# A change to a kernel

A Trainium2 kernel in Tile. Each change is traced through the code before it is run; then its result is given, and at the end why.

## The inputs

From the reference program:

~~~python
D_MODEL = 1024
BATCH = 1
SEQ = 2048
DEPTH = 1
CHUNK = 64
GROUP_W = 512
N_GROUPS = 3
D_MIX = N_GROUPS * GROUP_W
H_A = 4
DH_A = GROUP_W // H_A
CONV_K = 4
POOL_WINDOWS = (2, 4, 8, 16)
N_POOL = len(POOL_WINDOWS)
DC_B = GROUP_W // N_POOL
H_C = 4
DH_C = GROUP_W // H_C
N_MEM = 256
EPS = 1e-6
_SIZES = (2 * GROUP_W, GROUP_W, GROUP_W, GROUP_W, 2 * H_A, GROUP_W, GROUP_W, GROUP_W, GROUP_W)
N_IN = sum(_SIZES)
_OFFS = tuple(int(v) for v in np.cumsum(_SIZES)[:-1])
kernel_name = "hybrid_mlstm_pool_memattn_block"
_drawn_inputs = setup_inputs
def setup_inputs(seed: int = 0) -> dict:
    key = jax.random.key(seed)
    ks = jax.random.split(key, 16)
    nrm = jax.random.normal
    f32 = jnp.float32
    x = nrm(ks[0], (BATCH, SEQ, D_MODEL), f32)
    mem = nrm(ks[1], (BATCH, N_MEM, D_MODEL), f32)
    norm_g = 1.0 + 0.1 * nrm(ks[2], (DEPTH, D_MODEL), f32)
    w_in = nrm(ks[3], (DEPTH, D_MODEL, N_IN), f32) * D_MODEL ** -0.5
    b_i = 0.1 * nrm(ks[4], (DEPTH, H_A), f32)
    b_f = jnp.linspace(3.0, 6.0, H_A, dtype=f32)[None, :] + 0.1 * nrm(ks[5], (DEPTH, H_A), f32)
    b_gates = jnp.concatenate([b_i, b_f], axis=-1)
    conv_w = nrm(ks[6], (DEPTH, CONV_K, 2 * GROUP_W), f32) * CONV_K ** -0.5
    conv_b = 0.02 * nrm(ks[7], (DEPTH, 2 * GROUP_W), f32)
    mlstm_norm_g = 1.0 + 0.1 * nrm(ks[8], (DEPTH, GROUP_W), f32)
    pool_w = nrm(ks[9], (DEPTH, N_POOL, DC_B, DC_B), f32) * DC_B ** -0.5
    pool_scale = 1.0 + 0.1 * nrm(ks[10], (DEPTH, GROUP_W), f32)
    mem_norm_g = 1.0 + 0.1 * nrm(ks[11], (DEPTH, D_MODEL), f32)
    w_mem_kv = nrm(ks[12], (DEPTH, D_MODEL, 2 * GROUP_W), f32) * D_MODEL ** -0.5
    w_out = nrm(ks[13], (DEPTH, D_MIX, D_MODEL), f32) * D_MIX ** -0.5
    final_norm_g = 1.0 + 0.1 * nrm(ks[14], (D_MODEL,), f32)
    return {"x": x, "mem": mem, "norm_g": norm_g, "w_in": w_in, "b_gates": b_gates,
            "conv_w": conv_w, "conv_b": conv_b, "mlstm_norm_g": mlstm_norm_g,
            "pool_w": pool_w, "pool_scale": pool_scale, "mem_norm_g": mem_norm_g,
            "w_mem_kv": w_mem_kv, "w_out": w_out, "final_norm_g": final_norm_g}
def setup_inputs(seed=0):
    import zlib
    import numpy as np
    out = dict(_drawn_inputs(seed))
    spreads = {}
    factors = {'conv_b': 24.902, 'mem_norm_g': 8.0, 'mlstm_norm_g': 4.166, 'pool_scale': 4.37}
    for name, (base, spread) in spreads.items():
        noise = np.random.default_rng([zlib.crc32(name.encode()), seed]).standard_normal(out[name].shape)
        drawn = base * np.exp(spread * noise) if base else spread * noise
        out[name] = __import__('jax').numpy.asarray(drawn.astype(out[name].dtype))
    for name, factor in factors.items():
        out[name] = (out[name] * factor).astype(out[name].dtype)
    return out
~~~

## The kernel

This version passes the check below. Parts that the changes do not touch are left out, as marked.

~~~python
import math
from contextlib import ExitStack
import numpy as np
import concourse.bacc as bacc
import concourse.bass as bass
import concourse.tile as tile
from concourse import mybir
from concourse.bass_utils import run_bass_kernel_spmd
from concourse.masks import make_identity
F32 = mybir.dt.float32
F32R = mybir.dt.float32r
AF = mybir.ActivationFunctionType
ALU = mybir.AluOpType
AX = mybir.AxisListType
P = 128
SEQ = 2048
D = 1024
KD = D // P
NB = 4
BW = SEQ // NB
NT = SEQ // P
H = 4
GW = 512
NMEM = 256
MT = NMEM // P
KO = 3 * GW // P
WINS = (2, 4, 8, 16)
EPS = 1e-6
TOKW = (256, 256, 256, 256, 256, 264)
BIG = 1e30
SC = 1.0 / math.sqrt(P)
C_NG, C_MG, C_CW, C_CB, C_OG, C_RAT, NCOL = 0, 8, 16, 48, 56, 64, 128
def hybrid_block(tc, xT, xn, memT, wch, wtok, wtokg, wkm, wvm, wo, pw, cols, bg, gf, out):
    nc = tc.nc
    V, A, G, T = nc.vector, nc.scalar, nc.gpsimd, nc.tensor
    dma = nc.sync.dma_start
    NC_ = NT * H
    def r32(t):
        return t.bitcast(F32)
    now = [0]
    due = []
    def later(n, fn):
        due.append((now[0] + n, fn))
    def tick():
        now[0] += 1
        ready = [f for t, f in due if t <= now[0]]
        due[:] = [(t, f) for t, f in due if t > now[0]]
        for f in ready:
            f()
    def flush():
        while due:
            tick()
    def pool(name, bufs=1, side="left"):
        cm = tc.tile_pool(name=name, bufs=bufs, side=side, reuse_waits="tile")
        return cm, cm.__enter__()
    def close(cm):
        cm.__exit__(None, None, None)
    with ExitStack() as outer:
        cp = outer.enter_context(tc.tile_pool(name="cp", bufs=1))
        dp = outer.enter_context(tc.tile_pool(name="dp", bufs=1, space=bass.MemoryType.DRAM))
        ps = outer.enter_context(tc.tile_pool(name="ps", bufs=2, space=bass.MemoryType.PSUM))
# ... lines 62 to 68 stand in the diff
        mask = const([P, P], "mask")
        mhalf = const([P, 4], "mhalf")
        bgb = const([P, 8], "bgb")
        rt = const([P, NT], "rt")
        rm = const([P, MT], "rm")
        gat = const([P, NT, 8], "gat")
        tcols = const([P, 3, NC_], "tcols")
        decay = const([P, NC_], "decay")
        halo = const([P, 8, 4], "halo")
        d_qk = [dp.tile([P, 4, 8, P], F32, name=f"d_qk{b}", tag=f"d_qk{b}") for b in range(NB)]
        d_y = [dp.tile([P, 4, 8, P], F32, name=f"d_y{b}", tag=f"d_y{b}") for b in range(NB)]
# ... lines 80 to 86 stand in the diff
        make_identity(nc, ident)
        G.memset(mask, 0.0)
# ... lines 89 to 116 stand in the diff
            T.matmul(po, al, bh, start=False, stop=last)
        def rsqrt_mean(dst, src, w, n):
            ms = small([P, 16], "ms")
            V.tensor_scalar(ms[:, :w], src, 1.0 / n, EPS, ALU.mult, ALU.add)
            G.tensor_tensor(dst, ms[:, :w], mhalf[:, :w], ALU.pow)
        def sum_rows(acc, w):
            pr = bank([P, 4], "aux")
            for i in range(w):
                T.matmul(pr[:, i:i + 1], acc[:, i * P:(i + 1) * P], ones[:, 0:1], start=True, stop=True)
            return pr
        def diag(src_cols, w):
            dg = misc([P, 4, P], "dg")
            for i in range(w):
                V.tensor_scalar(dg[:, i], ident, src_cols[:, i:i + 1], None, ALU.mult)
            return dg
        def bcast_rows(dst, dg, w):
            pb = bank([P, 4, P], "aux")
            T.matmul(pb[:, :w], ones, dg[:, :w], start=True, stop=True)
            A.activation(dst, pb[:, :w].rearrange("p a b -> p (a b)"), AF.Copy)
        wshape = [P, KD, P]
# ... lines 137 to 143 stand in the diff
                proj_k(pp, W, b, k)
                if k == 3:
                    tick()
# ... lines 147 to 193 stand in the diff
                if k == 2 and prev is not None:
# ... lines 195 to 217 stand in the diff
        vml = kp.tile([P, MT, GW], F32R, name="vml", tag="k3")
        dma(bgb, bg.partition_broadcast(P))
        def tev(name, w=256):
            return misc([P, w], name, tag="tev", bufs=2)
        mh, ml = [], []
        pvm = [bank([P, GW], "pt") for _ in range(MT)]
        def mem_load():
            macc = tev("macc")
            for i in range(4):
                mh.append(misc([P, 2, NMEM], f"mh{i}", F32R))
                ml.append(misc([P, 2, NMEM], f"ml{i}", F32R))
                raw = misc([P, 2, NMEM], "mraw")
                dma(raw, memT[2 * i:2 * i + 2].rearrange("k p m -> p k m"))
                for q in range(2):
                    k = 2 * i + q
                    g = col[:, C_MG + k:C_MG + k + 1]
                    A.activation(mh[i][:, q], raw[:, q], AF.Copy, scale=g)
                    V.scalar_tensor_tensor(ml[i][:, q], raw[:, q], g, r32(mh[i][:, q]), ALU.mult, ALU.subtract)
                    if k == 0:
                        V.tensor_tensor(macc, raw[:, q], raw[:, q], ALU.mult)
                    else:
                        V.tensor_tensor(raw[:, q], raw[:, q], raw[:, q], ALU.mult)
                        V.tensor_tensor(macc, macc, raw[:, q], ALU.add)
            def norm():
                rsqrt_mean(rm, sum_rows(macc, MT)[:, :MT], MT, D)
                dg = diag(rm, MT)
                later(2, lambda: bcast_rows(rmb, dg, MT))
            later(1, norm)
        def mem_k(h):
            W = load_w(wkm[h], wshape, V)
            def go():
                pp = bank([P, NMEM], "aux")
# ... lines 250 to 256 left out
        def mem_v(q):
            W = load_w(wvm[q], [P, 2, GW], V)
            def go():
                for i in range(MT):
                    for kk in range(2):
                        k = 2 * q + kk
                        sl = slice(i * P, (i + 1) * P)
# ... lines 264 to 271 left out
        def gate_stats():
# ... lines 273 to 294 left out
            def s1():
                for dst, t in ((igT, igc), (lfT, lf)):
                    pt = bank([NC_, P], "aux")
# ... lines 298 to 302 left out
            def s2():
                pt = bank([1, 2, NC_], "aux")
                T.matmul(pt[:, 0], bT[:, P - 1:P], ident[:NC_, :NC_], start=True, stop=True)
                T.matmul(pt[:, 1], cm[:, P - 1:P], ident[:NC_, :NC_], start=True, stop=True)
                V.tensor_copy(rows[:, 0:2], pt)
                V.tensor_tensor(gm, gm, bL, ALU.add)
                V.memset(mp_[:, 0:H], 0.0)
                for h in range(H):
                    s = lambda r: r.rearrange("p (c h) -> p h c", h=H)[:, h]
                    V.tensor_tensor_scan(s(mn), s(bL), s(gm), 0.0, ALU.add, ALU.max)
                V.tensor_copy(mp_[:, H:], mn[:, :NC_ - H])
                V.tensor_tensor(dc, bL, mp_, ALU.add)
                V.tensor_tensor(dc, dc, mn, ALU.subtract)
            def s3():
                pt = bank([P, NC_], "aux")
                T.matmul(pt, ones[0:1], dc, start=True, stop=True)
                A.activation(decay, pt, AF.Exp)
                pt = bank([NC_, 1], "aux")
                T.matmul(pt, mp_, ones[0:1, 0:1], start=True, stop=True)
                V.tensor_copy(mpc[:NC_], pt)
                V.tensor_scalar(Am, cm, mpc[:NC_], None, ALU.max)
                A.activation(Em, Am, AF.Exp, scale=-1.0, bias=mpc[:NC_])
                V.tensor_scalar(nal[:NC_], Am[:, P - 1:P], -1.0, None, ALU.mult)
                A.activation(wT, aT, AF.Exp, bias=nal[:NC_])
                V.tensor_tensor(fl, Am, bT, ALU.add)
                A.activation(fl, fl, AF.Exp, scale=-1.0)
                V.tensor_scalar(fl, fl, math.sqrt(P), None, ALU.mult)
                dma(d_a, Am)
                dma(d_e, Em)
            def s4():
                pt = bank([P, 3, NC_], "aux")
                for i, t in enumerate((aT, wT, fl)):
                    T.transpose(pt[:, i], t, ident[:NC_, :NC_])
# ... lines 336 to 379 stand in the diff
                zs.append(z)
                tick()
            return zs
        def emit_y(slot, b, pp, z):
# ... lines 384 to 424 stand in the diff
            qh = misc([P, BW], "qh", F32R)
            ql = misc([P, BW], "ql", F32R)
            A.activation(qh, q, AF.Copy)
            V.tensor_tensor(ql, q, r32(qh), ALU.subtract)
            pes, pts, tt = [], [], []
            def scores(half):
                pS = bank([P, 2, NMEM], "aux")
                for i in range(2):
                    sl = slice((2 * half + i) * P, (2 * half + i + 1) * P)
                    mm3(pS[:, i], qh[:, sl], ql[:, sl], kmh[:, h], kml[:, h], True, True)
                nm = small([P, 2], "nmx")
                V.tensor_reduce(nm, pS, AX.X, ALU.max)
                V.tensor_scalar(nm, nm, -SC, None, ALU.mult)
                pe = misc([P, 2, NMEM], "pe")
                sm = small([P, 2], "smx")
                for i in range(2):
                    A.activation(pe[:, i], pS[:, i], AF.Exp, scale=SC, bias=nm[:, i:i + 1], accum_out=sm[:, i:i + 1])
                V.reciprocal(sm, sm)
                for i in range(2):
                    V.tensor_scalar(pe[:, i], pe[:, i], sm[:, i:i + 1], None, ALU.mult)
                pes.append(pe)
            def transposes(half):
                if half == 0:
                    pts.extend(bank([P, BW], "pt") for _ in range(MT))
                for m in range(MT):
                    for i in range(2):
                        o = (2 * half + i) * P
                        T.transpose(pts[m][:, o:o + P], pes[half][:, i, m * P:(m + 1) * P], ident)
                if half == 1:
                    for m in range(MT):
                        th = misc([P, BW], "th", F32R)
                        tl = misc([P, BW], "tl", F32R)
                        A.activation(th, pts[m], AF.Copy)
# ... lines 458 to 464 stand in the diff
                emit_y(4 + h, b, po, z)
            later(1, lambda: scores(0))
            later(2, lambda: scores(1))
# ... lines 468 to 537 stand in the diff
            dma(qk, d_qk[b][:, cc])
            Ab = st([P, H, P], "Ab")
            dma(Ab, d_a[hs].partition_broadcast(P))
# ... lines 541 to 546 stand in the diff
            dma(gz.rearrange("p a h d -> p (a h d)"), d_tok[c][:, GW:3 * GW])
            loaded[c] = qk, Ab, Eb, vt, gz
        def cell(c):
            qk, Ab, Eb, vt, gz = loaded.pop(c)
            hs = slice(c * H, (c + 1) * H)
            G.tensor_tensor(Ab, Ab, mask.unsqueeze(1).to_broadcast([P, H, P]), ALU.add)
            Dm = st([P, H, P], "Dm")
            for h in range(H):
                A.activation(Dm[:, h], Ab[:, h], AF.Exp, scale=-1.0, bias=aS[:, c * H + h:c * H + h + 1])
# ... lines 556 to 562 stand in the diff
                pS = bank([P, H, P], "aux")
                for h in range(H):
                    T.matmul(pS[:, h], qk[:, H + h], qk[:, h], start=True, stop=True)
                V.tensor_tensor(Dm, pS, Dm, ALU.mult)
            def s_kt():
                pK = bank([P, H, P], "aux")
                for h in range(H):
                    T.transpose(pK[:, h], qk[:, H + h], ident)
                V.tensor_tensor(kw, pK, wS[:, hs].unsqueeze(2).to_broadcast([P, H, P]), ALU.mult)
            def s_num(half):
                pN.append(bank([P, 2, 256], "pt"))
                for i in range(2):
                    h = 2 * half + i
                    if c > 0:
                        T.matmul(pN[half][:, i, 0:P + 1], Eb[:, h], Co[:, h], start=True, stop=False)
                    T.matmul(pN[half][:, i, 0:P + 1], Dm[:, h], vt[:, h], start=c == 0, stop=True)
            def s_kv(half):
                pC = bank([P, 2, 256], "aux")
                for i in range(2):
                    T.matmul(pC[:, i, 0:P + 1], kw[:, 2 * half + i], vt[:, 2 * half + i], start=True, stop=True)
                for i in range(2):
                    h = 2 * half + i
                    if c == 0:
                        V.tensor_copy(Cw[:, h], pC[:, i, 0:P + 1])
                    else:
                        V.scalar_tensor_tensor(Cw[:, h], Co[:, h], decay[:, c * H + h:c * H + h + 1],
                                               pC[:, i, 0:P + 1], ALU.mult, ALU.add)
            def s_h():
                rec = st([P, H], "rec")
# ... lines 592 to 599 left out
                sq = st([P, P], "sq")
                for h in range(H):
                    V.scalar_tensor_tensor(hh[:, h], pN[h // 2][:, h % 2, 0:P], rec[:, h:h + 1], gz[:, 0, h], ALU.mult, ALU.mult)
                    A.activation(sq, hh[:, h], AF.Square, accum_out=ss[:, h:h + 1])
                V.tensor_scalar(ss, ss, 1.0 / P, EPS, ALU.mult, ALU.add)
                G.tensor_tensor(ss, ss, mhalf[:, 0:H], ALU.pow)
                for h in range(H):
                    V.scalar_tensor_tensor(hh[:, h], hh[:, h], ss[:, h:h + 1], gz[:, 1, h], ALU.mult, ALU.mult)
            def s_y():
                pY = bank([P, H, P], "aux")
                for h in range(H):
                    T.transpose(pY[:, h], hh[:, h], ident)
                yh = st([P, H, P], "yah", F32R)
                yl = st([P, H, P], "yal", F32R)
                A.activation(yh, pY, AF.Copy)
                V.tensor_tensor(yl, pY, r32(yh), ALU.subtract)
                yas[c] = yh, yl
            later(1, s_scores)
            if c < NT - 1:
                later(2, s_kt)
            def nums():
                s_num(0)
                s_num(1)
                s_h()
            later(3, nums)
            if c < NT - 1:
                later(4, lambda: s_kv(0))
                later(5, lambda: s_kv(1))
            later(13, s_y)
# ... lines 629 to 657 stand in the diff
                    tick()
                for i in range(8, KO):
                    out_k(c, i, yas[c])
                    tick()
            else:
                flush()
                for n in range(2):
                    for i in range(8, KO):
# ... lines 666 to 672 stand in the diff
    win, wkv, wout = f("w_in")[0], f("w_mem_kv")[0], f("w_out")[0]
    cc = np.ascontiguousarray
    def chtile(w, c0):
        return w[:, c0:c0 + P].reshape(KD, P, P).transpose(1, 0, 2).reshape(P, D)
    chs = [j * P for j in range(8)] + [o + j * P for o in (2568, 3080, 3592, 4104) for j in range(4)]
    wch = np.stack([chtile(win, c) for c in chs]).reshape(24, P, KD, P)
    def moving(w, nk):
        kk = w.shape[0] // P // nk
        return w.reshape(kk, nk, P, w.shape[1]).transpose(0, 2, 1, 3).reshape(kk, P, nk * w.shape[1])
    wtok = np.stack([moving(win[:, 1024 + 256 * n:1280 + 256 * n], 4) for n in range(5)])
    wtokg = moving(win[:, 2304:2568], 4)
    wkm = np.stack([chtile(wkv, h * P) for h in range(H)]).reshape(H, P, KD, P)
    wvm = moving(wkv[:, GW:], 2).reshape(4, P, 2, GW)
    tr = lambda v, n: v.reshape(n, P).T
    ratio = np.array([[w / min(t + 1, w) for t in range(16)] for w in WINS], x.dtype).reshape(1, 64)
    cols = np.concatenate([
        tr(f("norm_g")[0], KD), tr(f("mem_norm_g")[0], KD),
        f("conv_w")[0].reshape(4, 8, P).transpose(2, 1, 0).reshape(P, 32), tr(f("conv_b")[0], 8),
        tr(f("mlstm_norm_g")[0], 4), tr(f("pool_scale")[0], 4), np.broadcast_to(ratio, (P, 64))], axis=1)
    pw = f("pool_w")[0].transpose(1, 0, 2)
    return {
        "xT": cc(x.T.reshape(KD, P, SEQ)), "xn": cc(x), "memT": cc(mem.T.reshape(KD, P, NMEM)),
        "wch": cc(wch), "wtok": cc(wtok), "wtokg": cc(wtokg), "wkm": cc(wkm), "wvm": cc(wvm),
        "wo": cc(wout.reshape(KO, P, D)), "pw": cc(pw), "cols": cc(cols),
        "bg": cc(f("b_gates")[0]), "gf": cc(f("final_norm_g")),
    }
def kernel(**inputs):
    arrays = {f"in_{n}_dram": a for n, a in _layout(inputs).items()}
# ... lines 701 to 707 stand in the diff
~~~

## The check

Each version is built for the chip and then run in the instruction-level simulator with its race detector on. The run must end, and the outputs must be finite and agree with the reference within bounds. A version can fail by a data race, a semaphore race, a deadlock, NaN or inf, wrong values, a read of memory that it has not written, or a refusal by the build. The simulator fills memory that was never written with NaN and refuses most reads of bytes that still belong to an earlier tile. Tile gives a tile its slot at its first write; tiles of one tag take their slots in the order in which the code first writes them, while other ready work may be reordered; a deadlock over slots is found when the kernel is built.

## Change 1, to the kernel above

~~~diff
--- before.py
+++ after.py
@@ -62,7 +62,7 @@
         def const(shape, name, dtype=F32):
             return cp.tile(shape, dtype, name=name, tag=name)
         def bank(shape, tag):
-            return ps.tile(list(shape), F32, name=tag, tag=tag, bufs=4 if tag == "mm" else 2)
+            return ps.tile(list(shape), F32, name=tag, tag=tag, bufs={"mm": 3, "pv": 1}.get(tag, 2))
         col = const([P, NCOL], "col")
         ident = const([P, P], "ident")
         ones = const([P, P], "ones")
@@ -80,7 +80,6 @@
         d_tok = [dp.tile([P, 3 * GW], F32, name=f"d_t{t}", tag=f"d_t{t}") for t in range(NT)]
         d_a = dp.tile([NC_, P], F32, name="d_a", tag="d_a")
         d_e = dp.tile([NC_, P], F32, name="d_e", tag="d_e")
-        dma(col, cols)
         V.memset(ones, 1.0)
         V.memset(mhalf, -0.5)
         V.memset(halo, 0.0)
@@ -89,28 +88,35 @@
         G.affine_select(out=mask, in_=mask, compare_op=ALU.is_ge, fill=BIG, base=0,
                         pattern=[[1, P]], channel_multiplier=-1)
         xcm, xp = pool("xp", side="right")
-        xh = [xp.tile([P, SEQ], F32R, name=f"xh{k}", tag=f"xh{k}") for k in range(KD)]
-        xl = [xp.tile([P, SEQ], F32R, name=f"xl{k}", tag=f"xl{k}") for k in range(KD)]
+        xs = [[xp.tile([P, 2, BW], F32R, name=f"x{b}_{k}", tag=f"x{b * KD + k}") for k in range(KD)] for b in range(NB)]
         bcm, bp = pool("bp")
         rbc = bp.tile([P, SEQ], F32, name="rbc", tag="rbc")
         rmb = bp.tile([P, NMEM], F32, name="rmb", tag="rmb")
         pwh = bp.tile([P, 4, P], F32R, name="pwh", tag="pwh")
         pwl = bp.tile([P, 4, P], F32R, name="pwl", tag="pwl")
         pools = {}
-        def misc(shape, name, dtype=F32, tag="m", bufs=None):
+        TAGS = {
+            "xr": ("xr", 4), "sq": ("sq", 2), "dg": ("dg", 1), "text": ("text", 2), "cacc": ("cacc", 2),
+            "mraw": ("mraw", 1),
+            "q": ("q", 1), "qh": ("qh", 2), "ql": ("ql", 2), "pe": ("pe", 4), "th": ("th", 2), "tl": ("tl", 2), "y": ("y", 2),
+            "p": ("q", 1), "phi": ("qh", 2), "plo": ("ql", 2), "usum": ("pe", 4), "uext": ("th", 2), "pwr": ("y", 2),
+        }
+        def misc(shape, name, dtype=F32, tag=None, bufs=None):
+            if tag is None:
+                tag, bufs = TAGS.get(name.rstrip("0123456789"), ("m", None))
             return pools["m"].tile(shape, dtype, name=name, tag=tag, bufs=bufs)
         def small(shape, name):
             return pools["m"].tile(shape, F32, name=name, tag="s" + "_".join(map(str, shape)), bufs=4)
-        def split(raw, shape, lo_eng, name="w"):
-            hi = pools["w"].tile(shape, F32R, name="whi", tag="whi")
-            lo = pools["w"].tile(shape, F32R, name="wlo", tag="wlo")
+        def split(raw, shape, lo_eng, wp):
+            hi = wp.tile(shape, F32R, name="whi", tag="whi")
+            lo = wp.tile(shape, F32R, name="wlo", tag="wlo")
             A.activation(hi, raw, AF.Copy)
             lo_eng.tensor_tensor(lo, raw, r32(hi), ALU.subtract)
             return hi, lo
-        def load_w(src, shape, lo_eng):
-            raw = pools["w"].tile(shape, F32, name="wraw", tag="wraw", bufs=1)
+        def load_w(src, shape, lo_eng, wp=None):
+            raw = wb.tile(shape, F32, name="wraw", tag="wraw", bufs=1)
             dma(raw, src)
-            return split(raw, shape, lo_eng)
+            return split(raw, shape, lo_eng, wp or wb)
         def mm3(po, ah, al, bh, bl, first, last):
             T.matmul(po, ah, bh, start=first, stop=False)
             T.matmul(po, ah, bl, start=False, stop=False)
@@ -137,7 +143,7 @@
         def blk(b):
             return slice(b * BW, (b + 1) * BW)
         def proj_k(pp, W, b, k):
-            mm3(pp, W[0][:, k], W[1][:, k], xh[k][:, blk(b)], xl[k][:, blk(b)], k == 0, k == KD - 1)
+            mm3(pp, W[0][:, k], W[1][:, k], xs[b][k][:, 0], xs[b][k][:, 1], k == 0, k == KD - 1)
         def proj(W, b):
             pp = bank([P, BW], "mm")
             for k in range(KD):
@@ -147,47 +153,67 @@
             return pp
         def evac_qk(j, b, pp):
             t = misc([P, BW + 4], "text")
-            V.tensor_copy(t[:, 0:3], halo[:, j, 0:3])
+            G.tensor_copy(t[:, 0:3], halo[:, j, 0:3])
             V.tensor_tensor(t[:, 3:BW + 3], pp, rbc[:, blk(b)], ALU.mult)
-            V.tensor_copy(halo[:, j, 0:3], t[:, BW:BW + 3])
+            G.tensor_copy(halo[:, j, 0:3], t[:, BW:BW + 3])
             w = lambda i: col[:, C_CW + 4 * j + i:C_CW + 4 * j + i + 1]
             c = misc([P, BW], "cacc")
-            V.tensor_scalar(c, t[:, 3:BW + 3], w(3), col[:, C_CB + j:C_CB + j + 1], ALU.mult, ALU.add)
+            if j < NG0:
+                V.tensor_scalar(c, t[:, 3:BW + 3], w(3), col[:, C_CB + j:C_CB + j + 1], ALU.mult, ALU.add)
+            else:
+                A.activation(c, t[:, 3:BW + 3], AF.Identity, scale=w(3), bias=col[:, C_CB + j:C_CB + j + 1])
             for i in (2, 1, 0):
                 V.scalar_tensor_tensor(c, t[:, i:i + BW], w(i), c, ALU.mult, ALU.add)
             A.activation(c, c, AF.Silu)
-            dma(d_qk[b][:, :, j, :], c.rearrange("p (a b) -> p a b", a=4))
+            nc.scalar.dma_start(d_qk[b][:, :, j, :], c.rearrange("p (a b) -> p a b", a=4))
         kcm, kp = pool("kp")
-        wcm, pools["w"] = pool("wa", 4)
+        wcm, wb = pool("wb", 2)
+        acm, wa = pool("wa", 2)
         mcm, pools["m"] = pool("m0", 12)
         NG0 = 3
         def load_x(b, k, acc):
             xr = misc([P, BW], "xr")
             dma(xr, xT[k, :, blk(b)])
             g = col[:, C_NG + k:C_NG + k + 1]
-            A.activation(xh[k][:, blk(b)], xr, AF.Copy, scale=g)
-            V.scalar_tensor_tensor(xl[k][:, blk(b)], xr, g, r32(xh[k][:, blk(b)]), ALU.mult, ALU.subtract)
+            xt = xs[b][k]
+            A.activation(xt[:, 0], xr, AF.Copy, scale=g)
+            V.scalar_tensor_tensor(xt[:, 1], xr, g, r32(xt[:, 0]), ALU.mult, ALU.subtract)
             if k == 0:
                 A.activation(acc, xr, AF.Square)
             else:
                 sq = misc([P, BW], "sq")
-                A.activation(sq, xr, AF.Square)
+                if k % 4 == 3:
+                    V.tensor_tensor(sq, xr, xr, ALU.mult)
+                else:
+                    A.activation(sq, xr, AF.Square)
                 G.tensor_tensor(acc, acc, sq, ALU.add)
         w0 = []
-        accs = {0: misc([P, BW], "acc")}
+        for j in range(NG0):
+            wp = wb if j < 2 else wa
+            raw = kp.tile(wshape, F32, name=f"w0raw{j}", tag=f"k{j}")
+            hi = wp.tile(wshape, F32R, name="whi", tag="whi")
+            lo = wp.tile(wshape, F32R, name="wlo", tag="wlo")
+            w0.append((hi, lo, raw))
+        def prep_w0(j, half):
+            hi, lo, raw = w0[j]
+            sl = slice(4 * half, 4 * half + 4)
+            dma(raw[:, sl], wch[j, :, sl])
+            A.activation(hi[:, sl], raw[:, sl], AF.Copy)
+            V.tensor_tensor(lo[:, sl], raw[:, sl], r32(hi[:, sl]), ALU.subtract)
+        acc2 = kp.tile([P, 2, BW], F32, name="acc2", tag="k3")
+        accs = [acc2[:, b % 2] for b in range(NB)]
+        prep_w0(0, 0)
+        dma(col, cols)
         for k in range(KD):
-            if k < NG0:
-                raw = kp.tile(wshape, F32, name=f"w0raw{k}", tag=f"k{k}")
-                dma(raw, wch[k])
-                w0.append(split(raw, wshape, V))
             load_x(0, k, accs[0])
+            if k < 5:
+                prep_w0(*((1, 0), (2, 0), (0, 1), (1, 1), (2, 1))[k])
         prev = None
         for b in range(NB):
-            if b + 1 < NB:
-                accs[b + 1] = misc([P, BW], "acc")
+            if b == 0:
                 for k in range(KD):
-                    load_x(b + 1, k, accs[b + 1])
-            pps = [bank([P, BW], "mm"), bank([P, BW], "pt" if b % 2 else "mm"), bank([P, BW], "pt" if b % 2 else "mm")]
+                    load_x(1, k, accs[1])
+            pps = [bank([P, BW], t) for t in (("pt", "pt", "pv") if b % 2 else ("mm", "mm", "mm"))]
             for k in range(KD):
                 for W, pp in zip(w0, pps):
                     proj_k(pp, W, b, k)
@@ -195,23 +221,36 @@
                     bcast_rows(rbc[:, blk(b - 1)], prev[0], 4)
                     for j, pp in enumerate(prev[1]):
                         evac_qk(j, b - 1, pp)
+                        if b + 1 < NB:
+                            for kk in ((0, 1, 2), (3, 4, 5), (6, 7))[j]:
+                                load_x(b + 1, kk, accs[b + 1])
             pr = sum_rows(accs[b], 4)
             rsqrt_mean(rt[:, 4 * b:4 * b + 4], pr, 4, D)
             prev = diag(rt[:, 4 * b:4 * b + 4], 4), pps
-        W = load_w(wch[NG0], wshape, G)
+            if b == 1:
+                nextW = load_w(wch[NG0], wshape, G, wa)
+        W = nextW
         for b in range(NB):
             pp = proj(W, b)
+            if b == 1:
+                nextW = load_w(wch[NG0 + 1], wshape, G)
             if b == 0:
                 bcast_rows(rbc[:, blk(NB - 1)], prev[0], 4)
                 for j, qq in enumerate(prev[1]):
                     evac_qk(j, NB - 1, qq)
             evac_qk(NG0, b, pp)
+        def load_tok(n, wp):
+            w = TOKW[n]
+            src = wtokg if w == 264 else wtok[n]
+            return [load_w(src[q].rearrange("p (k w) -> p k w", k=4), [P, 4, w], (G, V)[q], wp) for q in range(2)]
         for j in range(NG0 + 1, 8):
-            W = load_w(wch[j], wshape, G)
+            W = nextW
             for b in range(NB):
                 evac_qk(j, b, proj(W, b))
+                if b == 1:
+                    nextW = load_w(wch[j + 1], wshape, G, wb if j < 5 else wa) if j < 7 else load_tok(0, wb)
         close(mcm)
-        mcm, pools["m"] = pool("m1", 10)
+        mcm, pools["m"] = pool("m1", 8)
         kmh = kp.tile([P, H, NMEM], F32R, name="kmh", tag="k0")
         kml = kp.tile([P, H, NMEM], F32R, name="kml", tag="k1")
         vmh = kp.tile([P, MT, GW], F32R, name="vmh", tag="k2")
@@ -336,44 +375,55 @@
                 V.tensor_copy(tcols, pt)
             for i, f in enumerate((s1, s2, s3, s4)):
                 later(3 * i + 3, f)
-        for n in (0, 5, 1, 2, 3, 4):
+        order = (0, 5, 1, 2, 3, 4)
+        for idx, n in enumerate(order):
             w = TOKW[n]
-            src = wtokg if w == 264 else wtok[n]
-            Ws = [load_w(src[q].rearrange("p (k w) -> p k w", k=4), [P, 4, w], (G, V)[q]) for q in range(2)]
-            if n == 0:
-                mem_load()
+            Ws = nextW
             for t in range(NT):
                 pp = bank([P, w], "mm")
-                sl = slice(t * P, (t + 1) * P)
+                sl = slice(t % 4 * P, (t % 4 + 1) * P)
                 for k in range(KD):
                     W = Ws[k // 4]
-                    mm3(pp, xh[k][:, sl], xl[k][:, sl], W[0][:, k % 4], W[1][:, k % 4], k == 0, k == KD - 1)
+                    xt = xs[t // 4][k]
+                    mm3(pp, xt[:, 0, sl], xt[:, 1, sl], W[0][:, k % 4], W[1][:, k % 4], k == 0, k == KD - 1)
                 ev = tev("tev")
                 A.activation(ev, pp[:, :256], (AF.Copy, AF.Sigmoid, AF.Silu)[n // 2], scale=rt[:, t:t + 1])
-                dma(d_tok[t][:, n * 256:(n + 1) * 256], ev)
+                nc.scalar.dma_start(d_tok[t][:, n * 256:(n + 1) * 256], ev)
                 if w == 264:
                     V.scalar_tensor_tensor(gat[:, t], pp[:, 256:264], rt[:, t:t + 1], bgb, ALU.mult, ALU.add)
                 tick()
-                if n == 0 and 2 <= t < 10:
+                if idx == 0 and t == 4:
+                    mem_load()
+                if idx == 1 and 2 <= t < 10:
                     if t % 2 == 0:
                         mem_k(t // 2 - 1)
                     else:
                         mem_v(t // 2 - 1)
+                if t == 12:
+                    nextW = load_tok(order[idx + 1], (wa, wb)[idx % 2]) if idx < 5 else load_w(wch[20], wshape, G)
             if w == 264:
                 gate_stats()
         flush()
         close(mcm)
-        close(wcm)
+        close(acm)
         mcm, pools["m"] = pool("m2", 15)
-        wcm, pools["w"] = pool("wb", 2)
+        wseq = [wch[i + h] for h in range(4) for i in (20, 16)] + [wch[i + g] for g in (3, 2, 1, 0) for i in (12, 8)]
+        wseq = iter(wseq[1:])
+        wnext = [nextW]
+        def prefetch():
+            src = next(wseq, None)
+            wnext.append(load_w(src, wshape, G) if src is not None else None)
         pwr = misc([P, 4, P], "pwr")
         dma(pwr, pw)
         A.activation(pwh, pwr, AF.Copy)
         V.tensor_tensor(pwl, pwr, r32(pwh), ALU.subtract)
-        def gate(W, nm):
+        def gate(nm):
             zs = []
+            W = wnext.pop(0)
             for b in range(NB):
                 pp = proj(W, b)
+                if b == 1:
+                    prefetch()
                 z = misc([P, BW], nm, tag="z", bufs=5)
                 V.tensor_tensor(z, pp, rbc[:, blk(b)], ALU.mult)
                 A.activation(z, z, AF.Silu)
@@ -384,41 +434,34 @@
             y = misc([P, BW], "y")
             V.tensor_tensor(y, pp, z, ALU.mult)
             dma(d_y[b][:, :, slot, :], y.rearrange("p (a b) -> p a b", a=4))
-        HL = 15
-        uhalo = const([P, 16], "uhalo")
-        for g, win in enumerate(WINS):
-            zs = gate(load_w(wch[12 + g], wshape, G), "zb")
-            W = load_w(wch[8 + g], wshape, G)
-            for b in range(NB):
-                pp = proj(W, b)
-                u = misc([P, BW + 16], "uext")
-                if b == 0:
-                    G.memset(u[:, 0:HL], 0.0)
-                else:
-                    G.tensor_copy(u[:, 0:HL], uhalo[:, 0:HL])
-                V.tensor_tensor(u[:, HL:HL + BW], pp, rbc[:, blk(b)], ALU.mult)
-                if b + 1 < NB:
-                    G.tensor_copy(uhalo[:, 0:HL], u[:, BW:BW + HL])
-                src, step = u, 1
-                while step < win:
-                    s = misc([P, BW + 16], "usum")
-                    o = HL - (win - 2 * step)
-                    G.tensor_tensor(s[:, o:HL + BW], src[:, o:HL + BW], src[:, o - step:HL + BW - step], ALU.add)
-                    src, step = s, 2 * step
-                if b == 0:
-                    V.tensor_tensor(src[:, HL:HL + 16], src[:, HL:HL + 16], col[:, C_RAT + 16 * g:C_RAT + 16 * g + 16], ALU.mult)
-                p = misc([P, BW], "p")
-                V.scalar_tensor_tensor(p, src[:, HL:HL + BW], 1.0 / win, u[:, HL:HL + BW], ALU.mult, ALU.subtract)
-                phi = misc([P, BW], "phi", F32R)
-                plo = misc([P, BW], "plo", F32R)
-                A.activation(phi, p, AF.Copy)
-                V.tensor_tensor(plo, p, r32(phi), ALU.subtract)
-                def pool_mm(g=g, b=b, phi=phi, plo=plo, z=zs[b]):
-                    py = bank([P, BW], "aux")
-                    mm3(py, pwh[:, g], pwl[:, g], phi, plo, True, True)
-                    emit_y(g, b, py, z)
-                later(4, pool_mm)
-                tick()
+        korder = [8, 7, 9, 6, 10, 5, 11, 4, 0, 1, 2, 3]
+        woh, wol = {}, {}
+        def prep_wo(i):
+            k = korder[i]
+            if i < 8:
+                raw = wb.tile([P, D], F32, name="woraw", tag=("wraw", "whi", "wlo")[i % 3], bufs=1 if i % 3 == 0 else 2)
+            else:
+                raw = xp.tile([P, D], F32, name="woraw", tag=f"x{22 + i % 2}")
+            dma(raw, wo[k])
+            slot = 2 * i if i < 8 else 2 * i + 8
+            woh[k] = xp.tile([P, D], F32R, name=f"woh{k}", tag=f"x{slot}")
+            wol[k] = xp.tile([P, D], F32R, name=f"wol{k}", tag=f"x{slot + 1}")
+            if k >= 8:
+                A.activation(woh[k], raw, AF.Copy)
+                G.tensor_tensor(wol[k], raw, r32(woh[k]), ALU.subtract)
+            else:
+                g = col[:, C_OG + k:C_OG + k + 1]
+                A.activation(woh[k], raw, AF.Copy, scale=g)
+                V.scalar_tensor_tensor(wol[k], raw, g, r32(woh[k]), ALU.mult, ALU.subtract)
+        def load_y(c):
+            b, cc = divmod(c, 4)
+            yr = xp.tile([P, 8, P], F32, name="yr", tag="x16")
+            dma(yr, d_y[b][:, cc])
+            yh = xp.tile([P, 8, P], F32R, name="ybh", tag=f"x{17 + c % 2}")
+            yl = xp.tile([P, 8, P], F32R, name="ybl", tag=f"x{19 + c % 2}")
+            A.activation(yh, yr, AF.Copy)
+            G.tensor_tensor(yl, yr, r32(yh), ALU.subtract)
+            return yh, yl
         def attend(h, b, pp, z):
             q = misc([P, BW], "q")
             V.tensor_tensor(q, pp, rbc[:, blk(b)], ALU.mult)
@@ -458,7 +501,7 @@
                         V.tensor_tensor(tl, pts[m], r32(th), ALU.subtract)
                         tt.append((th, tl))
             def pv():
-                po = bank([P, BW], "mm")
+                po = bank([P, BW], "pv")
                 sl = slice(h * P, (h + 1) * P)
                 for m in range(MT):
                     mm3(po, vmh[:, m, sl], vml[:, m, sl], tt[m][0], tt[m][1], m == 0, m == MT - 1)
@@ -468,70 +511,91 @@
             later(3, lambda: transposes(0))
             later(4, lambda: transposes(1))
             later(5, pv)
+        ybs = {}
         for h in range(H):
-            zs = gate(load_w(wch[20 + h], wshape, G), "zc")
-            W = load_w(wch[16 + h], wshape, G)
+            zs = gate("zc")
+            W = wnext.pop(0)
             for b in range(NB):
                 attend(h, b, proj(W, b), zs[b])
-                if (h, b) != (H - 1, NB - 1):
-                    tick()
-        close(xcm)
-        ocm, op = pool("op", side="right")
-        woh = [op.tile([P, D], F32R, name=f"woh{k}", tag=f"woh{k}") for k in range(KO)]
-        wol = [op.tile([P, D], F32R, name=f"wol{k}", tag=f"wol{k}") for k in range(KO)]
-        gfb = op.tile([P, D], F32, name="gfb", tag="gfb")
-        korder = [8, 4, 9, 5, 10, 6, 11, 7, 0, 1, 2, 3]
-        def prep_wo(i):
-            k = korder[i]
-            raw = pools["w"].tile([P, D], F32, name="woraw", tag=("wraw", "whi", "wlo")[i % 3], bufs=1 if i % 3 == 0 else 2)
-            dma(raw, wo[k])
-            if k >= 8:
-                A.activation(woh[k], raw, AF.Copy)
-                G.tensor_tensor(wol[k], raw, r32(woh[k]), ALU.subtract)
-            else:
-                g = col[:, C_OG + k:C_OG + k + 1]
-                A.activation(woh[k], raw, AF.Copy, scale=g)
-                V.scalar_tensor_tensor(wol[k], raw, g, r32(woh[k]), ALU.mult, ALU.subtract)
-        def load_y(c):
-            b, cc = divmod(c, 4)
-            yr = op.tile([P, 8, P], F32, name="yr", tag="yr")
-            dma(yr, d_y[b][:, cc])
-            yh = op.tile([P, 8, P], F32R, name="ybh", tag="ybh", bufs=2)
-            yl = op.tile([P, 8, P], F32R, name="ybl", tag="ybl", bufs=2)
-            A.activation(yh, yr, AF.Copy)
-            G.tensor_tensor(yl, yr, r32(yh), ALU.subtract)
-            return yh, yl
+                if b == 1:
+                    prefetch()
+                tick()
         outs = {}
         def out_k(c, i, ys, cols_=(0, 1)):
             k = korder[i]
             yh, yl = (t[:, k - 4] if k >= 4 else t[:, k] for t in ys)
-            for p_, (l, w) in enumerate(((yh, woh[k]), (yh, wol[k]), (yl, woh[k]))):
-                for n in cols_:
-                    T.matmul(outs[c][n], l, w[:, n * 512:(n + 1) * 512], start=i == 0 and p_ == 0, stop=i == KO - 1 and p_ == 2)
-        ybs = {0: load_y(0)}
-        for i in range(KO):
-            prep_wo(i)
+            ops = ((yh, woh[k]), (yh, wol[k]), (yl, woh[k]))
+            seq = [(p_, n) for p_ in range(3) for n in cols_]
+            if i == 0:
+                seq.sort(key=lambda t: t[1])
+            for p_, n in seq:
+                l, w = ops[p_]
+                T.matmul(outs[c][n], l, w[:, n * 512:(n + 1) * 512], start=i == 0 and p_ == 0, stop=i == KO - 1 and p_ == 2)
+        ybs[1] = load_y(1)
+        HL = 15
+        uhalo = const([P, 16], "uhalo")
+        for g in (3, 2, 1, 0):
+            win = WINS[g]
+            zs = gate("zb")
+            W = wnext.pop(0)
+            for b in range(NB):
+                pp = proj(W, b)
+                if b == 1:
+                    prefetch()
+                u = misc([P, BW + 16], "uext")
+                if b == 0:
+                    G.memset(u[:, 0:HL], 0.0)
+                else:
+                    G.tensor_copy(u[:, 0:HL], uhalo[:, 0:HL])
+                V.tensor_tensor(u[:, HL:HL + BW], pp, rbc[:, blk(b)], ALU.mult)
+                if b + 1 < NB:
+                    G.tensor_copy(uhalo[:, 0:HL], u[:, BW:BW + HL])
+                src, step = u, 1
+                while step < win:
+                    s = misc([P, BW + 16], "usum")
+                    o = HL - (win - 2 * step)
+                    (G if step in (1, 4) else V).tensor_tensor(
+                        s[:, o:HL + BW], src[:, o:HL + BW], src[:, o - step:HL + BW - step], ALU.add)
+                    src, step = s, 2 * step
+                if b == 0:
+                    V.tensor_tensor(src[:, HL:HL + 16], src[:, HL:HL + 16], col[:, C_RAT + 16 * g:C_RAT + 16 * g + 16], ALU.mult)
+                p = misc([P, BW], "p")
+                V.scalar_tensor_tensor(p, src[:, HL:HL + BW], 1.0 / win, u[:, HL:HL + BW], ALU.mult, ALU.subtract)
+                phi = misc([P, BW], "phi", F32R)
+                plo = misc([P, BW], "plo", F32R)
+                A.activation(phi, p, AF.Copy)
+                V.tensor_tensor(plo, p, r32(phi), ALU.subtract)
+                def pool_mm(g=g, b=b, phi=phi, plo=plo, z=zs[b]):
+                    py = bank([P, BW], "pv")
+                    mm3(py, pwh[:, g], pwl[:, g], phi, plo, True, True)
+                    emit_y(g, b, py, z)
+                later(4, pool_mm)
+                if g == 0 and b < 2:
+                    for i in range(4 * b, 4 * b + 4):
+                        prep_wo(i)
+                if g == 0 and b == 3:
+                    ybs[0] = load_y(0)
+                if (g, b) != (0, NB - 1):
+                    tick()
+        gfb = xp.tile([P, D], F32, name="gfb", tag="x21")
         dma(gfb, gf.partition_broadcast(P))
         outs[0] = [bank([P, 512], "mm") for _ in range(2)]
         for i in range(8):
             out_k(0, i, ybs[0])
             tick()
         flush()
+        close(mcm)
         close(wcm)
-        close(mcm)
         close(kcm)
         close(bcm)
+        for i in range(8, KO):
+            prep_wo(i)
         scm, sp = pool("sp", 2)
-        NV = 3
-        vts = [sp.tile([P, H, P + 1], F32, name=f"vt{i}", tag=f"vt{i}", bufs=1) for i in range(NV)]
-        for t in vts:
-            G.memset(t[:, :, P:P + 1], 1.0)
-        Cn = [sp.tile([P, H, P + 1], F32, name=f"Cn{i}", tag=f"Cn{i}", bufs=1) for i in range(2)]
         aS, wS, fS = (tcols[:, i] for i in range(3))
         def st(shape, name, dtype=F32):
             return sp.tile(shape, dtype, name=name, tag=name)
         loaded, yas = {}, {}
-        def load_chunk(c):
+        def load_chunk(c, dma=nc.sync.dma_start):
             b, cc = divmod(c, 4)
             hs = slice(c * H, (c + 1) * H)
             qk = st([P, 8, P], "qk")
@@ -541,6 +605,9 @@
             Eb = st([P, H, P], "Eb")
             if c > 0:
                 dma(Eb, d_e[hs].partition_broadcast(P))
+            if c < NV:
+                vts.append(sp.tile([P, H, P + 1], F32, name=f"vt{c}", tag=f"vt{c}", bufs=1))
+                G.memset(vts[c][:, :, P:P + 1], 1.0)
             vt = vts[c % NV]
             dma(vt[:, :, 0:P], d_tok[c][:, 0:GW].rearrange("p (h d) -> p h d", h=H))
             gz = st([P, 2, H, P], "gz")
@@ -556,7 +623,7 @@
             if c > 0:
                 G.tensor_tensor(Eb, qk[:, 0:H], Eb, ALU.mult)
             Co, Cw = Cn[(c + 1) % 2], Cn[c % 2]
-            kw = st([P, H, P], "kw")
+            kw = sp.tile([P, H, P], F32, name="kw", tag="kw")
             hh = st([P, H, P], "hh")
             pN = []
             def s_scores():
@@ -629,29 +696,43 @@
         def finish(c, xr):
             xo = st([P, D], "xo")
             fs = st([P, 4], "fs")
+            last = c == NT - 1
+            if last:
+                xg = st([P, D], "qk")
             for n in range(2):
                 sl = slice(n * 512, (n + 1) * 512)
                 V.tensor_tensor(xo[:, sl], outs[c][n], xr[:, sl], ALU.add)
-                A.activation(xr[:, sl], xo[:, sl], AF.Square, accum_out=fs[:, n:n + 1])
-            V.tensor_tensor(fs[:, 2:3], fs[:, 0:1], fs[:, 1:2], ALU.add)
-            V.tensor_scalar(fs[:, 2:3], fs[:, 2:3], 1.0 / D, EPS, ALU.mult, ALU.add)
+                A.activation(xr[:, sl], xo[:, sl], AF.Square, scale=1.0 / math.sqrt(D), accum_out=fs[:, n:n + 1])
+                if last:
+                    V.tensor_tensor(xg[:, sl], xo[:, sl], gfb[:, sl], ALU.mult)
+            V.tensor_scalar(fs[:, 2:3], fs[:, 0:1], fs[:, 1:2], EPS, ALU.add, ALU.add)
             G.tensor_tensor(fs[:, 3:4], fs[:, 2:3], mhalf[:, 0:1], ALU.pow)
-            V.scalar_tensor_tensor(xo, xo, fs[:, 3:4], gfb, ALU.mult, ALU.mult)
-            dma(out[c * P:(c + 1) * P], xo)
+            if last:
+                for n in range(2):
+                    sl = slice(n * 512, (n + 1) * 512)
+                    V.tensor_scalar(xo[:, sl], xg[:, sl], fs[:, 3:4], None, ALU.mult)
+                    dma(out[c * P:(c + 1) * P, sl], xo[:, sl])
+            else:
+                V.scalar_tensor_tensor(xo, xo, fs[:, 3:4], gfb, ALU.mult, ALU.mult)
+                dma(out[c * P:(c + 1) * P], xo)
+        NV = 3
+        vts = []
         load_chunk(0)
         load_chunk(1)
+        Cn = [sp.tile([P, H, P + 1], F32, name=f"Cn{i}", tag=f"Cn{i}", bufs=1) for i in range(2)]
         cell(0)
         for c in range(NT):
             xr = st([P, D], "xr")
             dma(xr, xn[c * P:(c + 1) * P])
             if c + 1 < NT:
-                ybs[c + 1] = load_y(c + 1)
-                outs[c + 1] = [bank([P, 512], "mm") for _ in range(2)]
+                outs[c + 1] = [bank([P, 512], "pv" if n and c % 2 == 0 else "mm") for n in range(2)]
                 for i in range(8):
-                    if i == 4:
+                    if i == 0:
                         cell(c + 1)
                     out_k(c + 1, i, ybs[c + 1])
                     tick()
+                    if i == 1 and c + 2 < NT:
+                        ybs[c + 2] = load_y(c + 2)
                     if i == 5 and c + 2 < NT:
                         load_chunk(c + 2)
                 while c not in yas:
@@ -666,7 +747,7 @@
                         out_k(c, i, yas[c], (n,))
             finish(c, xr)
         close(scm)
-        close(ocm)
+        close(xcm)
 def _layout(inp):
     f = lambda n: np.asarray(inp[n])
     x, mem = f("x")[0], f("mem")[0]
@@ -701,7 +782,7 @@
     nc = bacc.Bacc("TRN2", target_bir_lowering=False, num_devices=1, dynamic_dma_scratch_size=1024)
     args = [nc.dram_tensor(n, a.shape, mybir.dt.from_np(a.dtype), kind="ExternalInput").ap() for n, a in arrays.items()]
     out = nc.dram_tensor("out_0_dram", (SEQ, D), F32, kind="ExternalOutput").ap()
-    with tile.TileContext(nc) as tc:
+    with tile.TileContext(nc, schedule_with_timeline_sim=True) as tc:
         hybrid_block(tc, *args, out)
     r = run_bass_kernel_spmd(nc, [arrays], core_ids=[0])
     return r.results[0]["out_0_dram"].reshape(1, SEQ, D)
~~~

### Trace

1. Hunks in order.
 - `bank`: "mm" 3, "pv" 1, others 2.
 - `dma(col, cols)` moves later. The x tiles become `xs[b][k]`, tags x0..x31, 4 KiB each.
 - `misc` gets per-name tags through `TAGS`. `split`/`load_w` take a pool argument.
 - `evac_qk` moves copies to G, a scale to A, and a store to the scalar queue.
 - `w0` is loaded in halves. `acc2` sits in kp tag k3. `load_x` calls are spread out.
 - Weights are prefetched one ahead through pools wb and wa. m1 has 8 bufs.
 - Token loop: `order`/`idx`, with `mem_load` moved to t == 4.
 - Wo, y and gf tiles move into xp tags. Attention runs before pooling, and `load_y` calls move.
 - Tail: chunk loads, `finish`, `outs` banks on mm/pv, and the timeline-sim flag.

2. PSUM: mm 3 + pv 1 + pt 2 + aux 2 = 8 banks, which is all that a partition has. For `pps`, b=0 takes three mm, b=1 takes pt, pt, pv, and b=2 takes mm again. Block 0 is evacuated at k == 2 of b=1, before that reuse. `outs[0]` takes two mm and `outs[1]` takes mm and pv. `outs[2]` takes two mm after `finish(0)`. This fits.

3. Weight slots. wb holds w0[0] and w0[1]; wa holds w0[2], then wch[3]. wch[4] and wch[5] go to wb, wch[6] and wch[7] to wa, and token set 0 to wb. Each old occupant's last `proj` is traced before or beside the new load and does not depend on it. In the token loop idx 0 reads wb, idx 1 reads wa while `mem_k`/`mem_v` use wb, and idx 5 reads wa while wch[20] goes to wb. `close(acm)` comes after idx 5, and `nextW` is in wb. No cycle here.

4. x loading. At b=1, k == 2, the three j trips load kk 0-2, 3-5, 6-7 of block 2; at b=2 the same for block 3. `accs[0]` is rewritten for block 2 after `sum_rows(accs[0], 4)` of block 0 at the end of b=0. `prep_w0` covers both halves of all three weights by k=4. `col` is loaded before the first `load_x`. All reads have writers.

5. `misc` in m1: `mh0..3` and `ml0..3` take tag "m", 8 tiles against 8 bufs; `mraw` and `dg` have their own tags. Whether `gate_stats` draws more from "m" stands on left-out lines, so nothing rests on it.

6. Identity activation with [P,1] scale and bias, G copies in SBUF, and `tensor_scalar` with a [P,1] input and a [P,1] scalar in `fs` (both F32) are legal. The Trainium skill's VectorE page asks only that two such scalars share a dtype.

7. Now the reordered second half. `wseq` after 20 gives 16, 21, 17, 22, 18, 23, 19, then 15, 11, 14, 10, 13, 9, 12, 8. The pops are gate then value for h = 0..3, then for g = 3..0. That matches.

8. `ybs[1] = load_y(1)` stands between the attention loop and the pool loop. It runs `dma(yr, d_y[b][:, cc])` with b=0, cc=1: all eight slots of d_y[0] at cc=1. Who has written those slots? `emit_y(4 + h, ...)` writes 4..7 and `emit_y(g, b, py, z)` writes 0..3. The pool loop comes after this line, so slots 0..3 have no writer in program order yet. Slot 7 for block 0 is also late: `attend(3, 0)` schedules `pv` at `later(5)`, and only four ticks follow in that loop. The read is therefore ordered before five of its producers.

9. Can it even be issued? `yr` has tag "x16", whose earlier tile is xs[2][0]; `ybh` is x18 (xs[2][2]) and `ybl` is x20. A slot is given up after all accessors of its old tile, and those include `proj(W, 2)` in every pool group, the last at g=0. So the DMA into `yr` waits for the last pool group's projection of block 2.

10. Does anything in the pool phase wait for that DMA? `dma(d_y[b][:, :, slot, :], ...)` with b=0 overlaps the read at cc=1, and it is traced after the read. The write-after-read edge holds it until `yr` is filled. Its source `y` has tag ("y", 2), so the slot stays occupied meanwhile.

11. Count the y slots. attend(3,0) emits y for d_y[0] slot 7 after the `load_y(1)` line: one slot stuck. attend(3,1..3) can pass through the other. Pool g=3, b=0 then takes a slot for d_y[0] slot 3: both are stuck. The next emit, g=3 b=1, cannot get a y, so its single "pv" bank is not released.

12. Spread of the block: `phi`/`plo` have 2 slots each, "q" 1, "th" (`uext`) 2, z 5, mm 3. With `pool_mm` halted, phi fills, then p, then u, so `proj` banks are not evacuated. The z tiles of g=3 are not all consumed, so the gates of g=2 run out of z. The matmuls of g=0, b=2 are behind all this on the PE. Thus xs[2][0] never frees, and the cycle closes: yr → proj(g=0, b=2) → z/pv/y → store to d_y[0] → yr. Reordering ready work cannot break it, since every edge is data or slot.

13. A second place: `ybs[0] = load_y(0)` at g == 0, b == 3. `pool_mm` of (0,0) is due at N+4, but only the ticks of b=0,1,2 have passed, so slot 0 of d_y[0] is traced as written after this read. With x16, x17 and x19 free by then, this one makes no cycle. It would read unwritten DRAM, and `out_k` uses it at k=4.

14. `prep_wo(0..7)` at g=0, b<2 writes x0..x15 after the last projections of blocks 0 and 1: sound. `gfb` on x21 and raws on x22/x23 follow the last x reads.

15. Weighing: the premature `load_y(1)` forms a slot cycle that exists on every schedule and is met when the kernel is scheduled, before any simulation. The unwritten read of d_y would be next if the build got through. The forecast is a deadlock found at build.

Verdict before the run: it deadlocks (chance of passing: 3 in 100).

### Result

The version deadlocked.

~~~text
DeadlockException: Deadlock detected!
Tile gfb_8081 (needed by I-8082, InstDMACopy from kernel.py::581) is waiting for a slot of tag 'x21' of pool 'xp' (bufs=1); all of that tag's slots are held by x2_5_136.
Tile woraw_8151 (needed by I-8152, InstDMACopy from kernel.py::445) is waiting for a slot of tag 'x22' of pool 'xp' (bufs=1); all of that tag's slots are held by x2_6_137.
Tile woraw_8157 (needed by I-8158, InstDMACopy from kernel.py::445) is waiting for a slot of tag 'x23' of pool 'xp' (bufs=1); all of that tag's slots are held by x2_7_138.
Tile yr_6725 (needed by I-6726, InstDMACopy from kernel.py::459) is waiting for a slot of tag 'x16' of pool 'xp' (bufs=1); all of that tag's slots are held by x2_0_131.
Tile y_7395 (needed by I-7396, InstTensorTensor from kernel.py::435) is waiting for a slot of tag 'y' (without tag= or offset=, a tile's tag is its name) of pool 'm2' (bufs=2); all of that tag's slots are held by y_7027, y_7347.
Tile pv_7438 (needed by I-7439, InstMatmult from kernel.py::121) is waiting for a slot of tag 'pv' (without tag= or offset=, a tile's tag is its name) of pool 'ps' (bufs=1); all of that tag's slots are held by pv_7391.
Tile zb_7526 (needed by I-7527, InstTensorTensor from kernel.py::428) is waiting for a slot of tag 'z' of pool 'm2' (bufs=5); all of that tag's slots are held by zb_7182, zb_7210, zb_7238, zb_7457, zb_7498.
Tile phi_7593 (needed by I-7595, InstActivation from kernel.py::566) is waiting for a slot of tag 'qh' of pool 'm2' (bufs=2); all of that tag's slots are held by phi_7374, phi_7421.
Tile p_7636 (needed by I-7637, InstTensorScalarPtr from kernel.py::563) is waiting for a slot of tag 'q' of pool 'm2' (bufs=1); all of that tag's slots are held by p_7591.
Tile uext_7720 (needed by I-7721, InstTensorCopy from kernel.py::549) is waiting for a slot of tag 'th' of pool 'm2' (bufs=2); all of that tag's slots are held by uext_7628, uext_7674.
[cut]
~~~

## Trying a fix

Steps 8 to 10 name the main fault. `yr_6725`, `ybs[1] = load_y(1)`, waits for `x16`, held by `x2_0_131`, which the last pool projection of block 2 still reads. The held `y_7027` and `y_7347` are likely the block 0 stores of g=3 and g=2, behind that read; `y_7395`, `pv`, `z`, `qh`, `q` and `th` queue after them. The message is cut. The load belongs after the last block 0 store and projection 2: the g=0, b=3 branch, beside `load_y(0)`. The same slip stands in the tail. `cell(0)` and `cell(1)` now share one tick N: `nums` of cell 1 reads `Cn[0]` at N+3, `s_kv` of cell 0 writes it at N+4 and N+5. Only the first trip needs `cell(c + 1)` two ticks later.

~~~diff
--- before.py
+++ after.py
@@ -532,5 +532,4 @@
                 l, w = ops[p_]
                 T.matmul(outs[c][n], l, w[:, n * 512:(n + 1) * 512], start=i == 0 and p_ == 0, stop=i == KO - 1 and p_ == 2)
-        ybs[1] = load_y(1)
         HL = 15
         uhalo = const([P, 16], "uhalo")
@@ -576,4 +575,5 @@
                 if g == 0 and b == 3:
                     ybs[0] = load_y(0)
+                    ybs[1] = load_y(1)
                 if (g, b) != (0, NB - 1):
                     tick()
@@ -728,5 +728,5 @@
                 outs[c + 1] = [bank([P, 512], "pv" if n and c % 2 == 0 else "mm") for n in range(2)]
                 for i in range(8):
-                    if i == 0:
+                    if i == (2 if c == 0 else 0):
                         cell(c + 1)
                     out_k(c + 1, i, ybs[c + 1])
~~~

`proj` ticks too, so `pool_mm` of (0, 0) is traced inside the block 2 projection, before both loads at b=3. Tags x16 to x20 then have no later projection. Cell 1's `nums` falls at N+5, behind the earlier queued `s_kv(1)`. By count, mm 3, pv 1 and the two y buffers suffice. The remaining risk is a fault in the tail that the deadlock hid, or space in `m2` and `sp`; the printed sizes fit. Chance of passing: 83 in 100.

The patched version passed the check.

The patched version, not run on a chip, passed: the slot cycle is gone, with printed `y`, `pv` and `z` counts unchanged. It cures the fault and keeps most of the change. It gives up issuing `load_y(1)` before the pool loop, and the first trip's `cell(c + 1)` at `i == 0`. No run tested the `cell` hunk alone, so only the count supports it. The links between tile ids and groups were inferred.

## Why change 1 failed

A DMA into a reused slot waits for the slot's last reader, and a store traced after an overlapping read waits for that read. With one slot per `x` tag, two for `y` and one for `pv`, the early load closes a loop through the pool phase. Before the change, `load_y(0)` followed both the pool and attention loops and wrote to a separate pool `op`; `load_y(1)` came in the tail.

By the code, a second rule was broken. A cell's `nums` must be traced after the previous cell's `s_kv`. Before the change `i == 4` set four ticks between `cell(0)` and `cell(1)`. No message showed this fault; at `i == 0`, `Cn[0]` would be read before its first write.

On a chip. The build stops while the instructions are being ordered, so no program exists and nothing reaches a chip.

The trace in hindsight. The forecast of a deadlock was right. Steps 9 and 10 decided it, with the part of step 8 on slots 0 to 3. The printed `proj` also ticks at `k == 3`, so an attention block gives two ticks, and steps 8, 11, 12 and 13 miscount.

Step 8: "only four ticks follow in that loop" is false. Seven follow, so slot 7 is traced before the load; the late producers are four, not "five".

Step 11: "attend(3,0) emits y for d_y[0] slot 7 after" is false. So "both are stuck" after g=3 b=0 is false too, since that emit holds only one slot. The emit that starves is likely g=2 b=1, not "g=3 b=1".

Step 12: "z tiles of g=3 are not all consumed" is likely false; by the ids, g=2 and g=1 hold them.

Step 13: `pool_mm` of (0,0) runs inside `proj` of b=2, before `load_y(0)`. That fault does not exist, and the patched version passes with that load where it was.

The trace never counts the ticks between `cell(0)` and `cell(1)` in the tail.

To carry over. When a load into a reused slot is moved earlier, check that the slot's last reader does not depend on stores that must wait for that load, and that all producers of the loaded data come first. Count deferred work by every `tick()`, including those inside helpers such as `proj`, and count the first trip of a loop on its own.
